# A change to a kernel

A Trainium2 kernel in raw Bass. Each change is traced through the code before it is run; then its result is given, and at the end why.

## The inputs

From the reference program:

~~~python
D_MODEL = 1024
BATCH = 1
SEQ = 256
DEPTH = 2
D_MIX = D_MODEL
D_CONV = D_MIX // 4
D_LRU = D_MIX // 4
D_ATTN = D_MIX // 2
CONV_KERNEL = 31
LRU_HEADS = 4
LRU_HEAD_DIM = D_LRU // LRU_HEADS
LRU_CONV = 4
LRU_C = 8.0
HEAD_DIM = 64
N_Q_HEADS = D_ATTN // HEAD_DIM
N_KV_HEADS = 2
GQA_REP = N_Q_HEADS // N_KV_HEADS
KV_DIM = N_KV_HEADS * HEAD_DIM
WINDOW = 128
BLOCK = 128
REL_BUCKETS = 32
REL_MAX_DIST = 128
D_FF = 2816
ALPHA = (2.0 * DEPTH) ** 0.25
BETA = (8.0 * DEPTH) ** -0.25
LN_EPS = 1e-5
D_IN = 2 * D_CONV + 2 * D_LRU + D_ATTN + 2 * KV_DIM
DEPTH_2 = 1
GRID_W = 64
CTX_LEN = 256
ATT_HEADS = 8
ATT_KV_HEADS = 2
ATT_GROUPS = ATT_HEADS // ATT_KV_HEADS
ATT_DIM = ATT_HEADS * HEAD_DIM
KV_DIM_2 = ATT_KV_HEADS * HEAD_DIM
ROPE_BASE = 10000.0
ATT_SCALE = HEAD_DIM ** -0.5
NEG_INF = -1e30
RWKV_HEADS = 8
RWKV_DIM = RWKV_HEADS * HEAD_DIM
DECAY_LORA = 64
ICL_LORA = 64
GATE_LORA = 128
GN_EPS = 64e-5
N_EXPERTS = 32
TOP_K = 4
D_EXPERT = D_MODEL
SWIGLU_LIMIT = 7.0
def setup_inputs(seed=0):
    out = dict(first_inputs(seed))
    for name, value in second_inputs(seed + 1).items():
        if name != "x":
            out[name + "_2"] = value
    return out
def setup_inputs(seed=0):
    import zlib
    import numpy as np
    out = dict(_drawn_inputs(seed))
    spreads = {}
    factors = {'conv_dw_b': 3.121,
     'conv_ln_b': 4.797,
     'lru_ba': 6.479,
     'lru_bx': 8.0,
     'attn_sinks': 8.0,
     'g_post_ffn_2': 4.015,
     'att_sinks_2': 8.0,
     'w2_f_2': 3.088,
     'ln_x_b_2': 3.653,
     'b_router_2': 2.857,
     'b_gate_up_2': 8.0,
     'b_down_2': 8.0}
    for name, (base, spread) in spreads.items():
        noise = np.random.default_rng([zlib.crc32(name.encode()), seed]).standard_normal(out[name].shape)
        drawn = base * np.exp(spread * noise) if base else spread * noise
        out[name] = jnp.asarray(drawn.astype(out[name].dtype))
    for name, factor in factors.items():
        out[name] = (out[name] * factor).astype(out[name].dtype)
    return out
~~~

## The kernel

This version passes the check below. Parts that the changes do not touch are left out, as marked.

~~~python
from contextlib import ExitStack
import math
import numpy as np
import concourse.bass as bass
from concourse import mybir
F32 = mybir.dt.float32
BF16 = mybir.dt.bfloat16
I32 = mybir.dt.int32
ALU = mybir.AluOpType
ACT = mybir.ActivationFunctionType
AX = mybir.AxisListType
P = 128
T = 256
D = 1024
KD = D // P
LAYERS = 2
F = 2816
FCH = F // 256
TAPS, LTAPS = 31, 4
HEADS = 8
BLK = 2048
RING = 6
ALPHA = (2.0 * LAYERS) ** 0.25
LN_EPS = 1e-5
# ... lines 25 to 27 left out
EXPERTS = 32
CAP = 64
PASSES = T // CAP
EXTRA = 16
CH = 64
# ... lines 33 to 38 stand in the diff
ADA_PART = 6
LAYER_BLOCKS = 2 * FFN_BLOCKS + IN_BLOCKS + OUT_BLOCKS
TURN_BLOCKS = LAYER_BLOCKS + 2 * ADA_PART
# ... lines 42 to 44 left out
ADA0 = LAYERS * LAYER_BLOCKS
PROJ0 = ADA0 + ADA_BLOCKS
# ... lines 47 to 49 left out
BLOCKS = MOE0 + EXPERTS * EXPERT_BLOCKS
# ... lines 51 to 74 left out
def constants():
# ... lines 76 to 113 left out
    slot = np.arange(P) % 64
# ... lines 115 to 118 left out
        both = np.concatenate([strict, incl], 1) * 1.0
# ... lines 120 to 130 left out
def bass_two_blocks(nc, weights, vectors, consts, x_t, ctx_t, moe_bias, out, stop=99):
    ctx = ExitStack()
    with ctx:
        def sb(name, shape, dt=F32):
            return ctx.enter_context(nc.sbuf_tensor(name, shape, dt))
        def sem(name):
            return ctx.enter_context(nc.semaphore(name))
        ps = ctx.enter_context(nc.psum_tensor("ps", [P, 8, 512], F32))
# ... lines 139 to 141 left out
        X = sb("X", [P, KD, T])
        EPS2 = sb("EPS2", [P, 4])
        arena = sb("arena", [P, 30868])
        rel_scratch = nc.dram_tensor("rel_scratch", [HEADS, P, 384], F32, kind="Internal").ap()
        def V(name, i=0, n=None):
            at, m = VEC[name]
            return vec[:, at + i:at + i + (1 if n is None else n)]
        def C(name):
            at, m = CON[name]
            return con[:, at:at + m]
        ident = C("ident")
        def area(start, *shape):
            n = int(np.prod(shape))
            a = arena[:, start:start + n]
            if len(shape) == 1:
                return a, start + n
            names = "abcd"[:len(shape)]
# ... lines 159 to 165 stand in the diff
        U, o = area(o, 14, T)
        YP, o = area(o, 2, TAPS - 1 + T)
# ... lines 168 to 174 left out
        YC, o = area(o, KD, T)
# ... lines 176 to 181 left out
        DN, o = area(o, HEADS, 2)
        LC, o = area(o, 2 * LAYERS)
# ... lines 184 to 196 stand in the diff
        ZR, _ = area(8192, 15, NSEQ, T + 2)
        G, _ = area(15932, 16, T)
# ... lines 199 to 262 left out
        turns = EXPERTS + EXTRA + 1
# ... lines 264 to 295 left out
        T3a, _ = area(22016, 3 * D // 2)
# ... lines 297 to 299 left out
        XT, _ = area(26260, 2, D)
        GR, _ = area(28308, D)
        GB, _ = area(29332, KD, P)
# ... lines 303 to 312 stand in the diff
        score_shifted, exp_ready, prob_ready = sem("score_shifted"), sem("exp_ready"), sem("prob_ready")
        pt_ready, pt_copied = sem("pt_ready"), sem("pt_copied")
        attn_ready, attn_copied = sem("attn_ready"), sem("attn_copied")
        lru_in, lru_gates, lru_acts, lru_m2 = sem("lru_in"), sem("lru_gates"), sem("lru_acts"), sem("lru_m2")
        lru_mult, lru_done = sem("lru_mult"), sem("lru_done")
        conv_ready, cmean_ready, cc_ready, csq_ready = (sem(n) for n in ("conv_ready", "cmean_ready", "cc_ready", "csq_ready"))
        cvar_ready, cstd_ready, cnorm_ready, conv_done = (sem(n) for n in ("cvar_ready", "cstd_ready", "cnorm_ready", "conv_done"))
# ... lines 320 to 356 left out
        LB = [l * TURN_BLOCKS for l in range(LAYERS)]
# ... lines 358 to 368 left out
        def _(sp):
            sp.dma_start(X[:, :, :], x_t).then_inc(x_loaded, 16)
            sp.dma_start(vec[:, :], vectors).then_inc(vec_loaded, 16)
            sp.dma_start(con[:, :], consts).then_inc(con_loaded, 16)
# ... lines 373 to 377 left out
            for b in range(RING, ordered * RING):
                sp.wait_ge(block_used, b - RING + 1)
                sp.dma_start(ring[:, b % RING, :], weights[stored(b), :, :]).then_inc(slot_loaded[b % RING], 16)
            with sp.Fori(ordered, rounds) as r:
                for s in range(RING):
                    sp.wait_ge(block_used, r * RING + (s - RING + 1))
                    sp.dma_start(ring[:, s, :], weights[r * RING + s, :, :]).then_inc(slot_loaded[s], 16)
            for b in range(rounds * RING, nblk):
                sp.wait_ge(block_used, b - RING + 1)
# ... lines 387 to 389 left out
            with sp.If(extra > 0):
                with sp.Fori(0, extra) as t:
                    who = sp.value_load(WHO[0:1, bass.ds(t, 1)], min_val=0, max_val=EXPERTS - 1)
                    for j in range(EXPERT_BLOCKS):
                        b = BLOCKS + j
                        sp.wait_ge(block_used, t * EXPERT_BLOCKS + (b - RING + 1))
# ... lines 396 to 398 left out
        def _(pool):
            pool.wait_ge(rv_ready, 1)
            pool.dma_start(rel_scratch, RV[0:HEADS, :].unsqueeze(1).broadcast_to([HEADS, P, 384])).then_inc(rv_stored, 16)
            pool.wait_ge(rv_stored, 16)
            for h in range(HEADS):
                band = bass.AP(rel_scratch.tensor, h * P * 384 + 127, [[383, P], [1, 256]])
# ... lines 405 to 411 stand in the diff
            nc.gpsimd.memset(TR[:, :, :], 1.0).then_inc(tri_one, 1)
            pool.wait_ge(tri_one, 1)
            nc.gpsimd.affine_select(out=TR[:, :, :], in_=TR[:, :, :], compare_op=ALU.is_gt, fill=0.0, base=0,
# ... lines 415 to 418 left out
        def _(pe):
            mm = nc.tensor.matmul
            def loaded(b):
                if isinstance(b, int):
# ... lines 423 to 430 stand in the diff
                        if which == 0 and J is not None:
                            pe.wait_ge(hidden_ready, J)
                        w = ring[:, s, :].rearrange("p (k n) -> p k n", k=KD)
# ... lines 434 to 474 stand in the diff
                    pe.wait_ge(act_step, ACT_STEP["silc_ready"])
                for some, place in ((range(4), 0), (range(4, 6), 2 * (q % 2))):
                    for i in some:
                        loaded(base + i)
                    for k in range(KD):
                        for i in some:
                            g = i % 4 + place
                            last = mm(ps[32 * g:32 * g + 32, bank, (i // 4) * T:(i // 4 + 1) * T], SILP[:, k, 0:32], W(base + i, KD)[:, k, :],
                                      start=(k == 0), stop=(k == KD - 1))
                            if k == KD - 1:
                                last.then_inc(block_used, 1)
            def mixer(l):
                base = LB[l] + FFN_BLOCKS
                for b in range(IN_BLOCKS):
                    loaded(base + b)
                    if b >= 4:
                        pe.wait_ge(u_copied, l * IN_BLOCKS + b - 3)
                    w = W(base + b, KD)
# ... lines 493 to 498 stand in the diff
                pe.wait_ge(u_copied, (l + 1) * IN_BLOCKS)
                for n in range(2):
                    last = nc.tensor.transpose(ps[:, 4, n * P:(n + 1) * P], U[:, 13, n * P:(n + 1) * P], ident)
                last.then_inc(vt_ready, 1)
                pe.wait_ge(lru_in, l + 1)
                for which in range(2):
# ... lines 505 to 508 left out
                for h in range(HEADS):
                    g, t = divmod(h, 4)
                    if h >= 4:
                        pe.wait_ge(score_read, l * HEADS + h - 3)
# ... lines 513 to 520 left out
                for t in range(2):
                    last = mm(ps[:, 4, 0:T], C("ones_c"), CV[:, t, :], start=(t == 0), stop=(t == 1))
                last.then_inc(cmean_ready, 1)
                pe.wait_ge(csq_ready, l + 1)
# ... lines 525 to 530 stand in the diff
                for q in range(6):
                    if q == 3:
# ... lines 533 to 535 left out
                    for i in range(4):
                        n = 4 * q + i
                        last = nc.tensor.transpose(ps[:, 4 + (q + 1) % 4, i * P:(i + 1) * P], SC[:, n // 3, n % 3, :], ident)
                    last.then_inc(pt_ready, 1)
                pe.wait_ge(pt_copied, (l + 1) * 6)
# ... lines 541 to 547 stand in the diff
                ada_rows(2 * l + 1, 6)
                if l == LAYERS - 1:
                    pe.wait_ge(ada_copied, 2 * LAYERS)
                    turned = ps[:, 7, 0:96].rearrange("p (q i f s) -> p q i f s", q=4, i=6, f=2)
                    picks = ident.rearrange("p (a b e) -> p a b e", a=2, b=2)[:, :, :, 0:2]
                    for f in range(2):
                        for q in range(2 * LAYERS):
                            mm(turned[:, q, 0:4, f, :], ADR[:, q * T + f * P:q * T + (f + 1) * P], picks.rearrange("p a b e -> p (a b) e"),
                               start=True, stop=True)
                        for h in range(2):
# ... lines 558 to 575 stand in the diff
                return slice(hp * 64, hp * 64 + 64)
            def second():
                pe.wait_ge(act_step, ACT_STEP["h_sq"])
                for k in range(KD):
                    last = mm(ps[:, 7, :], C("ones_d"), HSQ[:, k, :, :].rearrange("p s t -> p (s t)"), start=(k == 0), stop=(k == KD - 1))
                last.then_inc(pe_step, 1)
                pe.wait_ge(dve_step, DVE_STEP["h_ready"])
                for b in range(PROJ_BLOCKS):
                    loaded(PROJ0 + b)
                    w = W(PROJ0 + b, KD)
                    for f in range(2):
# ... lines 587 to 591 left out
                        dst = ps[:, c % 8, :].rearrange("p (s t) -> p s t", s=2)
# ... lines 593 to 600 left out
                    if 2 * b + 1 < ZT:
                        last.then_inc(block_used, 1)
                    else:
                        pe.wait_ge(tile_done, PROJ_BLOCKS)
                        pe.sem_inc(block_used, 1)
# ... lines 606 to 652 left out
                for d in range(2):
# ... lines 654 to 662 left out
                    for m in range(4):
# ... lines 664 to 709 left out
                        for x, c in enumerate(pair):
# ... lines 711 to 728 left out
                            for p in range(4):
                                for hp in range(2):
                                    dst = ps[two(hp), 7, p * CH:(p + 1) * CH]
                                    mm(dst, BK[two(hp), 0, p, :], UU[two(hp), p, :], start=True, stop=False)
                                    last = mm(dst, BK[two(hp), 1, p, :], VM[two(hp), c, p, :], start=False, stop=True)
                            if i >= 4:
                                for p in range(4):
                                    for hp in range(2):
                                        dst = ps[two(hp), 6, p * CH:(p + 1) * CH]
# ... lines 738 to 785 left out
            def moe():
# ... lines 787 to 827 left out
                def expert(E):
                    def products(bank, stationary, chooser, column, first):
# ... lines 830 to 832 left out
                        for k in range(KD):
                            for half in range(2):
# ... lines 835 to 839 left out
                                if k % 4 == 3:
                                    last.then_inc(block_used, 1)
# ... lines 842 to 869 left out
                    combine(EXPERTS)
# ... lines 871 to 877 stand in the diff
            for l in range(LAYERS):
                ffn(2 * l, LB[l])
                ln(3 * l)
                mixer(l)
                ln(3 * l + 1)
                ffn(2 * l + 1, LB[l] + FFN_BLOCKS + IN_BLOCKS + 2 * ADA_PART + OUT_BLOCKS)
                ln(3 * l + 2)
# ... lines 885 to 887 left out
        def _(act):
            A = nc.scalar.activation
            def ffn(n, base):
                def silu(used, buf, prev):
                    act.wait_ge(block_used, used)
                    if prev is not None:
                        act.wait_ge(hidden_ready, prev + 1)
                    A(SG[:, buf, :, :].rearrange("p f t -> p (f t)"), ps[:, 4 + buf, :], ACT.Silu).then_inc(silu_ready, 1)
                J0 = n * FCH
                silu(base + 1, J0 % 2, J0 - 1 if n else None)
# ... lines 898 to 908 stand in the diff
                half = slice(64 * (q % 2), 64 * (q % 2) + 64)
                at = 4 * T + (q // 2) * T
                A(ADR[half, at:at + T], ps[half, bank, T:2 * T], ACT.Copy).then_inc(ada_copied, 1)
            def mixer(l):
                for b in range(IN_BLOCKS):
                    act.wait_ge(block_used, LB[l] + FFN_BLOCKS + b + 1)
# ... lines 915 to 917 left out
                    elif b == 2:
                        A(XB[:, :, LTAPS - 1:], src, ACT.Copy).then_inc(u_copied, 1)
                    else:
                        A(U[:, 2 * b:2 * b + 2, :], src, ACT.Copy).then_inc(u_copied, 1)
                act.wait_ge(vt_ready, l + 1)
                A(VT[:, :, :].rearrange("p a b -> p (a b)"), ps[:, 4, 0:2 * P], ACT.Copy).then_inc(vt_copied, 1)
# ... lines 924 to 938 left out
                A(CQ[:, :, :], CV[:, :, :], ACT.Square).then_inc(csq_ready, 1)
                act.wait_ge(cvar_ready, l + 1)
                A(ST[:, 1, 0:T], ps[:, 4, T:2 * T], ACT.Sqrt, bias=EPS2[:, 0:1]).then_inc(cstd_ready, 1)
                act.wait_ge(lru_m2, l + 1)
                A(LR[:, 4, :, :], LR[:, 3, :, :], ACT.Sqrt).then_inc(lru_mult, 1)
                for q in range(6):
                    act.wait_ge(pt_ready, l * 6 + q + 1)
# ... lines 946 to 952 stand in the diff
                    A(ADT[:, :], ps[:, 7, 0:96], ACT.Copy).then_inc(ada_kept, 1)
                act.wait_ge(cnorm_ready, l + 1)
                for t in range(2):
# ... lines 956 to 962 stand in the diff
                last.then_inc(act_step, 1)
                act.wait_ge(pe_step, PE_STEP["h_ms"])
                A(RS[:, :, :].rearrange("p s t -> p (s t)"), ps[:, 7, :], ACT.Sqrt, bias=EPS2[:, 1:2]).then_inc(act_step, 1)
                for c in range(ZT):
                    if c % 2 == 0:
                        act.wait_ge(tile_done, c // 2 + 1)
                    else:
                        act.wait_ge(block_used, PROJ0 + c // 2 + 1)
# ... lines 971 to 974 left out
                    if c < 4:
                        A(QA[:, c, :], src[:, 1, :], ACT.Identity, bias=b).then_inc(z_copied, 1)
                    elif c < 6:
                        A((KA, VA)[c - 4][:, :, :], src, ACT.Identity, bias=b).then_inc(z_copied, 1)
                    elif c < 21:
                        s0 = 0 if 10 <= c < 20 else 1
                        A(ZR[:, c - 6, s0:2, 1:T + 1], src[:, s0:2, :], ACT.Identity, bias=b).then_inc(z_copied, 1)
                    else:
                        A(G[:, c - 21, :], src[:, 1, :], ACT.Sigmoid, bias=b).then_inc(z_copied, 1)
                act.wait_ge(pe_step, PE_STEP["vk_done"])
                A(VK[:, :, :].rearrange("p a b -> p (a b)"), ps[:, 5, :], ACT.Copy).then_inc(act_step, 1)
                for n in range(2):
# ... lines 987 to 989 left out
                    for q in range(8):
# ... lines 991 to 993 left out
                        A(P2[:, q, :, :].rearrange("p a b -> p (a b)"), ps[:, 4 + q % 4, :], ACT.Copy).then_inc(p2_copied, 1)
                    act.wait_ge(at_done, n + 1)
                    A(AT[:, :, n * P:(n + 1) * P], ps[:, 0, :].rearrange("p (a b) -> p a b", a=4), ACT.Copy).then_inc(at_copied, 1)
                act.wait_ge(dve_step, DVE_STEP["kk_raw"])
                A(BF[:, :, :], KK[:, :, :], ACT.Square).then_inc(act_step, 1)
                A(SH[:, 12, :, :], SH[:, 12, :, :], ACT.Tanh).then_inc(act_step, 1)
                act.wait_ge(pe_step, PE_STEP["kk_sum"])
                A(BF[:, :, :], ps[:, 1:5, :], ACT.Sqrt).then_inc(act_step, 1)
                act.wait_ge(pe_step, PE_STEP["vm_done"])
                A(VM[:, :, :, :].rearrange("p (b c) d e -> p b (c d e)", b=4), ps[:, 4:8, :], ACT.Copy).then_inc(act_step, 1)
                for d in range(2):
# ... lines 1005 to 1018 left out
                    for m in range(4):
# ... lines 1020 to 1029 left out
                        for x in range(2):
# ... lines 1031 to 1034 left out
                            A(UU[:, :, :].rearrange("p a b -> p (a b)"), ps[:, 3, 256:512], ACT.Copy).then_inc(uu_ready, 1)
                A(SH[:, 14, 1, :], SH[:, 14, 1, :], ACT.Sigmoid).then_inc(act_step, 1)
                act.wait_ge(dve_step, DVE_STEP["y_centred"])
                A(YQ[:, :, :], YO[:, :, :], ACT.Square).then_inc(act_step, 1)
                act.wait_ge(pe_step, PE_STEP["y_var"])
                A(YQ[:, :, :].rearrange("p (b a) t -> p b (a t)", b=2), ps[:, 2:4, :], ACT.Sqrt, bias=EPS2[:, 2:3]).then_inc(act_step, 1)
                act.wait_ge(block_used, OUT0 + OUT_BLOCKS)
                A(MH[:, :, :].rearrange("p (b a) t -> p b (a t)", a=2), ps[:, 0:4, :], ACT.Square).then_inc(act_step, 1)
                act.wait_ge(pe_step, PE_STEP["mix_ms"])
                A(RS[:, 0, :], ps[:, 4, 0:T], ACT.Sqrt, bias=EPS2[:, 1:2]).then_inc(act_step, 1)
                act.wait_ge(dve_step, DVE_STEP["xm_ready"])
                A(MH[:, :, :], X[:, :, :], ACT.Square).then_inc(act_step, 1)
                act.wait_ge(pe_step, PE_STEP["f_ms"])
                A(RS[:, 1, :], ps[:, 5, 0:T], ACT.Sqrt, bias=EPS2[:, 1:2]).then_inc(act_step, 1)
            def moe():
                act.wait_ge(tok_done, 1)
                A(HT[:, :, :].rearrange("p n d -> p (n d)"), ps[:, 0:4, :].rearrange("p b n -> p (b n)"), ACT.Copy).then_inc(tok_copied, 1)
                act.wait_ge(tok_done, 2)
                A(XT[:, :, :].rearrange("p n d -> p (n d)"), ps[:, 4:8, :].rearrange("p b n -> p (b n)"), ACT.Copy).then_inc(tok_copied, 1)
                act.wait_ge(tok_done, 3)
                A(GR[:, :], ps[:, 1:3, :].rearrange("p b n -> p (b n)"), ACT.Copy).then_inc(tok_copied, 1)
                act.wait_ge(dve_step, DVE_STEP["lg_shift"])
                A(EX[:, :, :], EX[:, :, :], ACT.Exp).then_inc(act_step, 1)
                def tokens(E1):
                    act.wait_ge(gather_done, E1)
                    A(XE[:, :, :].rearrange("p k n -> p (k n)"), ps[:, 2, :], ACT.Copy).then_inc(xe_ready, 1)
                act.sem_inc(yb_ready, 1)
                tokens(1)
                def expert(E, used):
                    for c in range(2):
                        act.wait_ge(clipped, E * 2 + (c + 1))
                        act.wait_ge(glu_done, E * 2 + (c + 1))
                        A(SGM[:, :], TG[:, :], ACT.Sigmoid, scale=1.702).then_inc(sigm_ready, 1)
                        if c == 0:
                            act.wait_ge(pt_turned, E + 1)
                            A(PTE[:, :, :].rearrange("p n s -> p (n s)"), ps[:, 6, 0:2 * P], ACT.Copy).then_inc(pte_ready, 1)
                    tokens(E + 2)
                    act.wait_ge(act_turned, E + 1)
                    A(AT_[:, :, :].rearrange("p k n -> p (k n)"), ps[:, 4, :], ACT.Copy).then_inc(actt_ready, 1)
                    act.wait_ge(block_used, used + EXPERT_BLOCKS)
                    A(YBE[:, :], ps[:, 5, :], ACT.Copy).then_inc(yb_ready, 1)
# ... lines 1076 to 1083 left out
                for n in range(2):
                    last = A(SS[:, n:n + 1], SS[:, n:n + 1], ACT.Sqrt, bias=EPS2[:, 1:2], scale=1.0 / D)
                last.then_inc(act_step, 1)
# ... lines 1087 to 1104 stand in the diff
        def _(dve):
            v = nc.vector
            chain = [0]
            def link(ins):
                chain[0] += 1
                ins.then_inc(dve_chain, 1)
                dve.wait_ge(dve_chain, chain[0])
            acc8 = ps[:, 0:4, :].rearrange("p b (a t) -> p (b a) t", a=2)
            def ffn(n, base):
                def hidden(J1, buf, used):
                    dve.wait_ge(silu_ready, J1)
                    dve.wait_ge(block_used, used)
                    v.tensor_tensor(HF[:, buf, :, :].rearrange("p f t -> p (f t)"), ps[:, 6 + buf, :],
                                    SG[:, buf, :, :].rearrange("p f t -> p (f t)"), ALU.mult).then_inc(hidden_ready, 1)
                J0 = n * FCH
                hidden(J0 + 1, J0 % 2, base + 2)
# ... lines 1121 to 1142 stand in the diff
                for j in range(TAPS):
                    for t in range(2):
                        w = V(f"dw_w{l}", t * TAPS + j)
                        if j == 0:
                            last = v.tensor_scalar(CV[:, t, :], YP[:, t, 0:T], w, V(f"dw_b{l}", t), ALU.mult, ALU.add)
# ... lines 1148 to 1150 left out
                dve.sem_inc(conv_ready, 1)
                dve.wait_ge(u_copied, l * IN_BLOCKS + 3)
# ... lines 1153 to 1160 left out
                dve.sem_inc(lru_in, 1)
                dve.wait_ge(bias_loaded, 16 * 2 * HEADS)
                for h in range(HEADS):
                    dve.wait_ge(score_ready, l * HEADS + h + 1)
                    v.scalar_tensor_tensor(out=SC[:, h, :, :].rearrange("p a b -> p (a b)"), in0=ps[:, h % 4, 0:3 * P], scalar=0.125,
                                           in1=BT[:, h, :, :].rearrange("p a b -> p (a b)"),
                                           op0=ALU.mult, op1=ALU.add).then_inc(score_read, 1)
                dve.wait_ge(score_read, (l + 1) * HEADS)
# ... lines 1169 to 1175 left out
                v.tensor_tensor(SC[:, :, :, :].rearrange("p h a b -> p (h a) b"), SC[:, :, :, :].rearrange("p h a b -> p (h a) b"),
                                MM[:, :, :].rearrange("p h a -> p (h a)").unsqueeze(2).broadcast_to([P, HEADS * 3, P]),
                                ALU.subtract).then_inc(score_shifted, 1)
                dve.wait_ge(cmean_ready, l + 1)
                link(v.tensor_copy(ST[:, 2, 0:T], ps[:, 4, 0:T]))
                v.tensor_tensor(CV[:, :, :], CV[:, :, :], ST[:, 2, 0:T].unsqueeze(1).broadcast_to([P, 2, T]), ALU.subtract).then_inc(cc_ready, 1)
# ... lines 1182 to 1200 left out
                v.tensor_tensor(YC[:, 2:4, :], LR[:, 6, :, :], LR[:, 7, :, :], ALU.mult).then_inc(lru_done, 1)
                dve.wait_ge(cstd_ready, l + 1)
                link(v.reciprocal(ST[:, 3, 0:T], ST[:, 1, 0:T]))
# ... lines 1204 to 1210 stand in the diff
                v.memset(RESET[:, :, 0:1], 0.0)
                dve.wait_ge(ada_kept, 1)
                link(v.tensor_tensor(ADA[:, :, :], ADT[:, :].rearrange("p (c s) -> p c s", s=2),
                                     V("b_ada", 0, 48).unsqueeze(2).broadcast_to([P, 48, 2]), ALU.add))
                for s_ in range(2):
                    link(v.scalar_tensor_tensor(out=GS[:, :, s_], in0=ADA[:, 8:16, s_], scalar=1.0, in1=V("g_pre_mix", 0, 8), op0=ALU.add, op1=ALU.mult))
                link(v.tensor_tensor(GP, ADA[:, 16:24, 1], V("g_post_mix", 0, 8), ALU.mult))
# ... lines 1218 to 1228 left out
                for t in range(5):
                    src, dst = (QA[:, t, :], QR[:, t, :]) if t < 4 else (KA[:, 1, :], KR[:, 1, :])
# ... lines 1231 to 1234 left out
                for c in range(15):
                    s0 = 0 if 4 <= c < 14 else 1
                    z = ZR[:, c, s0:2, :]
                    dst = SH[:, c, s0:2, :]
# ... lines 1239 to 1243 left out
                for n in range(2):
# ... lines 1245 to 1257 left out
                    v.tensor_tensor(s3, s3, MX.unsqueeze(2).broadcast_to([P, HEADS, 512]), ALU.subtract).then_inc(s2_shifted, 1)
# ... lines 1259 to 1262 left out
                    v.tensor_tensor(s3, s3, DN2.unsqueeze(2).broadcast_to([P, HEADS, 512]), ALU.mult).then_inc(s2_prob, 1)
# ... lines 1264 to 1273 left out
                for d in range(2):
# ... lines 1275 to 1317 left out
                    for m in range(4):
# ... lines 1319 to 1347 left out
                        for x in range(2):
# ... lines 1349 to 1352 left out
                            if i >= 4:
                                dst = YO_at(c)
# ... lines 1355 to 1402 left out
            def moe():
# ... lines 1404 to 1486 left out
                dve.sem_inc(extra_ready, 1)
                def expert(E, used):
                    dve.wait_ge(block_used, used)
                    select(SELD, E, seld_ready)
                    for c in range(2):
                        dve.wait_ge(block_used, used + (4 * c + 4))
# ... lines 1493 to 1515 left out
                for n in range(2):
                    v.tensor_tensor_reduce(out=HT[:, n, :], in0=YT[:, n, :], in1=YT[:, n, :], scale=1.0, scalar=0.0, op0=ALU.mult, op1=ALU.add, accum_out=SS[:, n:n + 1]).then_inc(y_sum, 1)
                dve.wait_ge(y_sum, 2)
                dve.sem_inc(dve_step, 1)
# ... lines 1520 to 1525 left out
            v.memset(EPS2[:, 0:1], LN_EPS)
            v.memset(EPS2[:, 1:2], RMS_EPS)
            v.memset(EPS2[:, 2:3], GN_EPS)
            v.memset(YP[:, :, 0:TAPS - 1], 0.0)
# ... lines 1530 to 1537 stand in the diff
            link(v.tensor_tensor(LT[:, 2, :], LT[:, 2, :], LT[:, 1, :], ALU.mult))
            link(v.tensor_tensor(LT[:, 3, :], LT[:, 2, :], LT[:, 2, :], ALU.mult))
# ... lines 1540 to 1544 left out
            link(v.tensor_scalar(LT[:, 5, :], V("lam", 0, 2 * LAYERS), -1.0, 0.0, ALU.mult, ALU.max))
            link(v.scalar_tensor_tensor(out=LT[:, 5, :], in0=LT[:, 4, :], scalar=2.0, in1=LT[:, 5, :], op0=ALU.mult, op1=ALU.add))
            link(v.tensor_scalar(LC[:, :], LT[:, 5, :], -8.0, None, ALU.mult))
            link(v.tensor_scalar(LN_[:, :], LT[:, 5, :], 8.0, None, ALU.mult))
            dve.wait_ge(rel_ready, 1)
# ... lines 1550 to 1560 stand in the diff
    f = {k: np.asarray(v) for k, v in inputs.items()}
    def cols(a):
        a = np.ascontiguousarray(a).reshape(-1, P)
        return a.T
    def rows(a):
        a = np.asarray(a).reshape(1, -1)
        return np.broadcast_to(a, (P, a.shape[1]))
# ... lines 1568 to 1591 left out
        for which, w in ((0, f["lru_wa"][l]), (1, f["lru_wx"][l])):
# ... lines 1593 to 1601 left out
    W = np.zeros((BLOCKS, P, BLK), np.float32)
# ... lines 1603 to 1630 left out
    bias = np.concatenate([b, b, b], 0)
# ... lines 1632 to 1683 left out
~~~

## The check

Each version is built for the chip and then run in the instruction-level simulator with its race detector on. The run must end, and the outputs must be finite and agree with the reference within bounds. A version can fail by a data race, a semaphore race, a deadlock, NaN or inf, wrong values, a read of memory that it has not written, or a refusal by the build. The simulator fills memory that was never written with NaN and refuses most reads of bytes that still belong to an earlier tile.

## Change 1, to the kernel above

~~~diff
--- before.py
+++ after.py
@@ -33,6 +33,7 @@
 NSEQ = 2
 ZT = 37
 FFN_BLOCKS = 3 * FCH
+LN_ACT, LN_DVE = 12, 4
 IN_BLOCKS = 7
 OUT_BLOCKS = 4
 ADA_BLOCKS = 24
@@ -159,7 +160,7 @@
             return a.rearrange("p (" + " ".join(names) + ") -> p " + " ".join(names),
                                **{k: s for k, s in zip(names[1:], shape[1:])}), start + n
         o = 0
-        XS, o = area(o, KD, T)
+        XH, o = area(o, 2, D)
         ST, o = area(o, 4, 512)
         SG, o = area(o, 2, 2, T)
         HF, o = area(o, 2, 2, T)
@@ -184,13 +185,15 @@
         LN_, o = area(o, 2 * LAYERS)
         LT, o = area(o, 6, 2 * LAYERS)
         RV, o = area(o, 384)
-        ZERO, o = area(o, 640)
+        RES, o = area(o, 2, P)
+        BS, o = area(o, 2, 2, 6)
+        MV, o = area(o, 2, 2)
+        SD, o = area(o, 4)
+        RD, o = area(o, 2)
         ADR, o = area(o, 6 * T)
         ADT, o = area(o, 96)
         first_end = o
         assert o <= 30868
-        zero16 = ZERO[:, :].bitcast(BF16)
-        zl, zr = zero16[:, 0:P], zero16[:, P:P + 512]
         H, _ = area(0, KD, NSEQ, T)
         HSQ, _ = area(4096, KD, NSEQ, T)
         SH, _ = area(0, 15, NSEQ, T)
@@ -303,10 +306,10 @@
         slot_loaded = [sem(f"slot_loaded{i}") for i in range(RING)]
         block_used = sem("block_used")
         vec_loaded, con_loaded, x_loaded = sem("vec_loaded"), sem("con_loaded"), sem("x_loaded")
-        zero_ready = sem("zero_ready")
+        pads_zeroed, res_ready = sem("pads_zeroed"), sem("res_ready")
         silu_ready, hidden_ready = sem("silu_ready"), sem("hidden_ready")
-        sum_ready, mean_ready, centred, squared = (sem(n) for n in ("sum_ready", "mean_ready", "centred", "squared"))
-        var_ready, std_ready, x_ready = sem("var_ready"), sem("std_ready"), sem("x_ready")
+        acc_half, var_ready, std_ready = sem("acc_half"), sem("var_ready"), sem("std_ready")
+        xh_ready, xt_done, xa_ready, xd_ready = (sem(n) for n in ("xh_ready", "xt_done", "xa_ready", "xd_ready"))
         u_copied = sem("u_copied")
         vt_ready, vt_copied = sem("vt_ready"), sem("vt_copied")
         score_ready, score_read = sem("score_ready"), sem("score_read")
@@ -405,7 +408,8 @@
                 own = bass.AP(rel_scratch.tensor, h * P * 384 + 127 + P, [[383, P], [1, P]])
                 pool.dma_start(BT[:, h, 0, :], own).then_inc(bias_loaded, 16)
                 pool.dma_start(BT[:, h, 1:3, :].rearrange("p a b -> p (a b)"), band).then_inc(bias_loaded, 16)
-            pool.wait_ge(x_ready, 6)
+            pool.wait_ge(xa_ready, 6 * LN_ACT)
+            pool.wait_ge(xd_ready, 6 * LN_DVE)
             pool.dma_start(H[:, :, 0, :], ctx_t).then_inc(ctx_loaded, 16)
             pool.wait_ge(dve_step, DVE_STEP["f_ready"])
             pool.dma_start(BR[0:96, :], moe_bias).then_inc(bias_in, 16)
@@ -423,8 +427,21 @@
                     pe.wait_ge(slot_loaded[b % RING], 16 * (b // RING + 1))
             def W(b, k):
                 return ring[:, b % RING, :].rearrange("p (k n) -> p k n", k=k)
+            def x_column(m, k):
+                if m == 0:
+                    return
+                h, j = divmod(k, 4)
+                if j < 2:
+                    pe.wait_ge(xa_ready, (m - 1) * LN_ACT + KD + 2 * h + j + 1)
+                else:
+                    pe.wait_ge(xd_ready, (m - 1) * LN_DVE + 2 * h + j - 1)
+            def residual(which, halves):
+                for n in halves:
+                    for k in range(KD):
+                        mm(ps[:, 2 * n + k // 4, (k % 4) * P:(k % 4 + 1) * P], X[:, k, n * P:(n + 1) * P], RES[:, which, :],
+                           start=(k % 4 == 0), stop=False, skip_group_check=True)
             def ffn(n, base):
-                def chunk_gate_up(slot, turns, J, buf):
+                def chunk_gate_up(slot, turns, J, buf, m=None):
                     for which in range(2):
                         s = (slot + which) % RING
                         pe.wait_ge(slot_loaded[s], turns[which])
@@ -434,41 +451,43 @@
                         dst = ps[:, 4 + 2 * which + buf, :].rearrange("p (f t) -> p f t", f=2)
                         for f in range(2):
                             for k in range(KD):
+                                if m is not None and which == 0 and f == 0:
+                                    x_column(m, k)
                                 last = mm(dst[:, f, :], w[:, k, f * P:(f + 1) * P], X[:, k, :],
                                           start=(k == 0), stop=(k == KD - 1))
                         last.then_inc(block_used, 1)
-                def chunk_down(slot, turn, J1, buf):
+                def chunk_down(slot, turn, J1, buf, ends=False):
                     pe.wait_ge(slot_loaded[slot % RING], turn)
                     pe.wait_ge(hidden_ready, J1 + 1)
                     w = ring[:, slot % RING, :].rearrange("p (f n) -> p f n", f=2)
-                    for f in range(2):
-                        for d in range(KD):
-                            last = mm(acc8[:, d, :], w[:, f, d * P:(d + 1) * P], HF[:, buf, f, :],
-                                      start=False, stop=False, skip_group_check=True)
+                    for half in range(2):
+                        for f in range(2):
+                            for c in range(2):
+                                last = mm(ps[:, 2 * half + c, :], HF[:, buf, f, half * P:(half + 1) * P], w[:, f, c * 512:(c + 1) * 512],
+                                          start=False, stop=False, skip_group_check=True)
+                        if ends and half == 0:
+                            last.then_inc(acc_half, 1)
                     last.then_inc(block_used, 1)
-                for b in range(4):
-                    mm(ps[:, b, :], zl, zr, start=True, stop=False, skip_group_check=True)
                 J0 = n * FCH
+                m = 3 * (n // 2) + 2 * (n % 2)
                 def turn(b):
                     return 16 * (b // RING + 1)
-                chunk_gate_up(base, [turn(base), turn(base + 1)], J0 if n else None, J0 % 2)
+                chunk_gate_up(base, [turn(base), turn(base + 1)], J0 if n else None, J0 % 2, m)
+                residual(0, range(2))
                 with pe.Fori(0, (FCH - 1) // 2) as i:
                     for h in range(2):
                         b = base + 2 + 3 * h
                         chunk_gate_up(b, [i * 16 + turn(b), i * 16 + turn(b + 1)], i * 2 + (J0 + 1 + h), (J0 + 1 + h) % 2)
                         chunk_down(b + 2, i * 16 + turn(b + 2), i * 2 + (J0 + 1 + h), (J0 + h) % 2)
-                chunk_down(base + 2 + 3 * (FCH - 1), turn(base + 2 + 3 * (FCH - 1)), J0 + FCH, (J0 + FCH - 1) % 2)
+                chunk_down(base + 2 + 3 * (FCH - 1), turn(base + 2 + 3 * (FCH - 1)), J0 + FCH, (J0 + FCH - 1) % 2, True)
             acc8 = ps[:, 0:4, :].rearrange("p b (a t) -> p (b a) t", a=2)
             def ln(m):
-                pe.wait_ge(sum_ready, m + 1)
-                for k in range(KD):
-                    last = mm(ps[:, 4, 0:T], C("ones_d"), X[:, k, :], start=(k == 0), stop=(k == KD - 1))
-                last.then_inc(mean_ready, 1)
-                pe.wait_ge(squared, m + 1)
-                for k in range(KD):
-                    last = mm(ps[:, 5, 0:T], C("ones_d"), XS[:, k, :], start=(k == 0), stop=(k == KD - 1))
-                last.then_inc(var_ready, 1)
-                pe.wait_ge(x_ready, m + 1)
+                for n in range(2):
+                    for h in range(2):
+                        pe.wait_ge(xh_ready, 4 * m + 2 * n + h + 1)
+                        for j in range(4):
+                            last = nc.tensor.transpose(ps[:, 2 * n + h, j * P:(j + 1) * P], XH[:, n, (4 * h + j) * P:(4 * h + j + 1) * P], ident)
+                        last.then_inc(xt_done, 1)
             def ada_rows(q, bank):
                 base = LB[q // 2] + FFN_BLOCKS + IN_BLOCKS + (q % 2) * ADA_PART
                 if q == 0:
@@ -493,6 +512,8 @@
                     dst = ps[:, 4 + b % 4, :].rearrange("p (f t) -> p f t", f=2)
                     for f in range(2):
                         for k in range(KD):
+                            if b == 0 and f == 0:
+                                x_column(3 * l + 1, k)
                             last = mm(dst[:, f, :], w[:, k, f * P:(f + 1) * P], X[:, k, :],
                                       start=(k == 0), stop=(k == KD - 1))
                     last.then_inc(block_used, 1)
@@ -525,6 +546,8 @@
                 for t in range(2):
                     last = mm(ps[:, 4, T:2 * T], C("ones_c"), CQ[:, t, :], start=(t == 0), stop=(t == 1))
                 last.then_inc(cvar_ready, 1)
+                pe.wait_ge(score_read, (l + 1) * HEADS)
+                residual(1, range(2))
                 pe.wait_ge(prob_ready, l + 1)
                 pe.wait_ge(lru_acts, l + 1)
                 pe.wait_ge(ada_copied, 2 * l + 1)
@@ -541,7 +564,7 @@
                 for h in range(HEADS):
                     g, t = divmod(h, 4)
                     for n in range(2):
-                        dst = ps[g * 64:g * 64 + 64, t // 2, (t % 2) * T + n * P:(t % 2) * T + (n + 1) * P]
+                        dst = ps[g * 64:g * 64 + 64, 4 + t // 2, (t % 2) * T + n * P:(t % 2) * T + (n + 1) * P]
                         for j in range(n + 1):
                             last = mm(dst, VT[:, j, g * 64:g * 64 + 64], PT[:, h, n + j, :], start=(j == 0), stop=(j == n))
                 last.then_inc(attn_ready, 1)
@@ -558,18 +581,30 @@
                             last = mm(turned[:, 2 * h:2 * h + 2, 4:6, f, :], ADR[:, (4 + h) * T + f * P:(4 + h) * T + (f + 1) * P], picks,
                                       start=True, stop=True)
                     last.then_inc(ada_turned, 1)
-                pe.wait_ge(attn_copied, l + 1)
-                pe.wait_ge(lru_done, l + 1)
-                pe.wait_ge(conv_done, l + 1)
                 base += IN_BLOCKS + 2 * ADA_PART
+                def out_columns(k, n, ends=False):
+                    for b in range(OUT_BLOCKS):
+                        last = mm(ps[:, 2 * n + b // 2, (b % 2) * 256:(b % 2 + 1) * 256], YC[:, k, n * P:(n + 1) * P], W(base + b, KD)[:, k, :],
+                                  start=False, stop=False, skip_group_check=True)
+                        if ends:
+                            last.then_inc(block_used, 1)
+                    return last
                 for b in range(OUT_BLOCKS):
                     loaded(base + b)
-                    w = W(base + b, KD)
-                    for f in range(2):
-                        for k in range(KD):
-                            last = mm(acc8[:, 2 * b + f, :], w[:, k, f * P:(f + 1) * P], YC[:, k, :],
-                                      start=(k == 0), stop=(k == KD - 1))
-                    last.then_inc(block_used, 1)
+                pe.wait_ge(lru_done, l + 1)
+                for k in (2, 3):
+                    for n in range(2):
+                        out_columns(k, n)
+                pe.wait_ge(conv_done, l + 1)
+                for k in (0, 1):
+                    for n in range(2):
+                        out_columns(k, n)
+                pe.wait_ge(attn_copied, l + 1)
+                for n in range(2):
+                    for k in range(4, KD):
+                        last = out_columns(k, n, n == 1 and k == KD - 1)
+                    if n == 0:
+                        last.then_inc(acc_half, 1)
             def order(d):
                 return list(range(8)) if d == 0 else [3, 2, 1, 0, 7, 6, 5, 4]
             def two(hp):
@@ -871,7 +906,7 @@
             pe.wait_ge(x_loaded, 16)
             pe.wait_ge(vec_loaded, 16)
             pe.wait_ge(con_loaded, 16)
-            pe.wait_ge(zero_ready, 1)
+            pe.wait_ge(res_ready, 1)
             mm(ps[0:HEADS, 7, 0:P], V("rel_bias", 0, HEADS)[0:32, :], C("bucket")[0:32, :],
                start=True, stop=True).then_inc(rel_ready, 1)
             pe.wait_ge(rv_ready, 1)
@@ -898,11 +933,17 @@
                 with act.Fori(0, (FCH - 1) // 2) as i:
                     for h in range(2):
                         silu(i * 6 + (base + 3 + 3 * h), (J0 + 1 + h) % 2, i * 2 + (J0 + h))
-            def ln(m):
-                act.wait_ge(centred, m + 1)
-                A(XS[:, :, :], X[:, :, :], ACT.Square).then_inc(squared, 1)
-                act.wait_ge(var_ready, m + 1)
-                A(ST[:, 0, 0:T], ps[:, 5, 0:T], ACT.Sqrt, bias=EPS2[:, 0:1]).then_inc(std_ready, 1)
+            def ln(m, eps):
+                for n in range(2):
+                    act.wait_ge(var_ready, 2 * m + n + 1)
+                    A(SD[:, n:n + 1], MV[:, n, 1:2], ACT.Sqrt, bias=EPS2[:, eps:eps + 1]).then_inc(std_ready, 1)
+                for n in range(2):
+                    for h in range(2):
+                        act.wait_ge(xt_done, 4 * m + 2 * n + h + 1)
+                        for j in range(2 if n else 4):
+                            k = 4 * h + j
+                            A(X[:, k, n * P:(n + 1) * P], ps[:, 2 * n + h, j * P:(j + 1) * P], ACT.Identity,
+                              scale=V("ln_g", m * KD + k), bias=V("ln_b", m * KD + k)).then_inc(xa_ready, 1)
             def keep_ada(q, bank):
                 act.wait_ge(block_used, LB[q // 2] + FFN_BLOCKS + IN_BLOCKS + (q % 2 + 1) * ADA_PART)
                 A(ADR[:, q * T:(q + 1) * T], ps[:, bank, 0:T], ACT.Copy)
@@ -946,7 +987,7 @@
                     A(PT[:, :, :, :].rearrange("p h a b -> p (h a b)")[:, q * 512:(q + 1) * 512], ps[:, 4 + (q + 1) % 4, :],
                       ACT.Copy).then_inc(pt_copied, 1)
                 act.wait_ge(attn_ready, l + 1)
-                A(YC[:, 4:8, :].rearrange("p (b a) t -> p b (a t)", a=2), ps[:, 0:2, :], ACT.Copy).then_inc(attn_copied, 1)
+                A(YC[:, 4:8, :].rearrange("p (b a) t -> p b (a t)", a=2), ps[:, 4:6, :], ACT.Copy).then_inc(attn_copied, 1)
                 keep_ada(2 * l + 1, 6)
                 if l == LAYERS - 1:
                     act.wait_ge(ada_turned, 1)
@@ -956,7 +997,8 @@
                     last = A(YC[:, t, :], CV[:, t, :], ACT.Silu, scale=V(f"cln_g{l}", t), bias=V(f"cln_b{l}", t))
                 last.then_inc(conv_done, 1)
             def second():
-                act.wait_ge(x_ready, 6)
+                act.wait_ge(xa_ready, 6 * LN_ACT)
+                act.wait_ge(xd_ready, 6 * LN_DVE)
                 act.wait_ge(ctx_loaded, 16)
                 for s_, src in enumerate((H[:, :, 0, :], X[:, :, :])):
                     last = A(HSQ[:, :, s_, :], src, ACT.Square)
@@ -1087,18 +1129,18 @@
             act.wait_ge(vec_loaded, 16)
             act.wait_ge(silp_zeroed, 1)
             A(SILP[:, :, 0:2], V("c", 0, 16).rearrange("p (k s) -> p k s", s=2), ACT.Silu).then_inc(act_step, 1)
-            act.wait_ge(zero_ready, 1)
+            act.wait_ge(pads_zeroed, 1)
             A(LT[:, 0, :], V("lam", 0, 2 * LAYERS), ACT.Abs).then_inc(lam_abs, 1)
             act.wait_ge(lam_abs, 1)
             A(LT[:, 1, :], LT[:, 0, :], ACT.Exp, scale=-1.0).then_inc(lam_exp, 1)
             act.wait_ge(lam_exp, 1)
             for l in range(LAYERS):
                 ffn(2 * l, LB[l])
-                ln(3 * l)
+                ln(3 * l, 3)
                 mixer(l)
-                ln(3 * l + 1)
+                ln(3 * l + 1, 0)
                 ffn(2 * l + 1, LB[l] + FFN_BLOCKS + IN_BLOCKS + 2 * ADA_PART + OUT_BLOCKS)
-                ln(3 * l + 2)
+                ln(3 * l + 2, 3)
             second()
             moe()
         @block.vector
@@ -1121,22 +1163,26 @@
                 with dve.Fori(0, (FCH - 1) // 2) as i:
                     for h in range(2):
                         hidden(i * 2 + (J0 + 2 + h), (J0 + 1 + h) % 2, i * 6 + (base + 4 + 3 * h))
-            def ln(m, scale, used):
-                dve.wait_ge(block_used, used)
-                link(v.tensor_scalar(XS[:, :, :], acc8, scale, None, ALU.mult))
-                v.scalar_tensor_tensor(out=X[:, :, :], in0=X[:, :, :], scalar=ALPHA, in1=XS[:, :, :],
-                                       op0=ALU.mult, op1=ALU.add).then_inc(sum_ready, 1)
-                dve.wait_ge(mean_ready, m + 1)
-                link(v.tensor_copy(ST[:, 2, 0:T], ps[:, 4, 0:T]))
-                v.tensor_tensor(X[:, :, :], X[:, :, :], ST[:, 2, 0:T].unsqueeze(1).broadcast_to([P, KD, T]),
-                                ALU.subtract).then_inc(centred, 1)
-                dve.wait_ge(std_ready, m + 1)
-                link(v.reciprocal(ST[:, 3, 0:T], ST[:, 0, 0:T]))
-                dve.wait_ge(squared, m + 1)
-                link(v.tensor_tensor(X[:, :, :], X[:, :, :], ST[:, 3, 0:T].unsqueeze(1).broadcast_to([P, KD, T]), ALU.mult))
-                for k in range(KD):
-                    last = v.tensor_scalar(X[:, k, :], X[:, k, :], V("ln_g", m * KD + k), V("ln_b", m * KD + k), ALU.mult, ALU.add)
-                last.then_inc(x_ready, 1)
+            def ln(m, used):
+                for n in range(2):
+                    if n == 0:
+                        dve.wait_ge(acc_half, m + 1)
+                    else:
+                        dve.wait_ge(block_used, used)
+                    v.bn_stats(BS[:, n, 0, :], ps[:, 2 * n, :])
+                    link(v.bn_stats(BS[:, n, 1, :], ps[:, 2 * n + 1, :]))
+                    v.bn_aggr(MV[:, n, :], BS[:, n, :, :]).then_inc(var_ready, 1)
+                    dve.wait_ge(std_ready, 2 * m + n + 1)
+                    link(v.reciprocal(RD[:, n:n + 1], SD[:, n:n + 1]))
+                    for h in range(2):
+                        v.tensor_scalar(XH[:, n, h * 512:(h + 1) * 512], ps[:, 2 * n + h, :], MV[:, n, 0:1], RD[:, n:n + 1],
+                                        ALU.subtract, ALU.mult).then_inc(xh_ready, 1)
+                for h in range(2):
+                    dve.wait_ge(xt_done, 4 * m + 2 + h + 1)
+                    for j in range(2, 4):
+                        k = 4 * h + j
+                        v.tensor_scalar(X[:, k, P:2 * P], ps[:, 2 + h, j * P:(j + 1) * P], V("ln_g", m * KD + k), V("ln_b", m * KD + k),
+                                        ALU.mult, ALU.add).then_inc(xd_ready, 1)
             def mixer(l):
                 dve.wait_ge(u_copied, l * IN_BLOCKS + 2)
                 link(v.tensor_tensor(YP[:, :, TAPS - 1:], U[:, 0:2, :], U[:, 2:4, :], ALU.mult))
@@ -1204,7 +1250,8 @@
                 v.tensor_tensor(CV[:, :, :], CV[:, :, :], ST[:, 3, 0:T].unsqueeze(1).broadcast_to([P, 2, T]), ALU.mult).then_inc(cnorm_ready, 1)
             dve.sem_inc(hidden_ready, 1)
             def second():
-                dve.wait_ge(x_ready, 6)
+                dve.wait_ge(xa_ready, 6 * LN_ACT)
+                dve.wait_ge(xd_ready, 6 * LN_DVE)
                 v.memset(ZR[:, :, :, 0:1], 0.0)
                 v.memset(ZR[:, :, :, T + 1:T + 2], 0.0).then_inc(dve_step, 1)
                 link(v.memset(RESET[:, :, :], 1.0))
@@ -1530,8 +1577,11 @@
             v.memset(XB[:, :, 0:LTAPS - 1], 0.0)
             v.memset(RV[0:HEADS, :], NEG)
             v.memset(SILP[:, :, 0:32], 0.0).then_inc(silp_zeroed, 1)
-            link(v.memset(ZERO[:, :], 0.0))
-            dve.sem_inc(zero_ready, 1)
+            v.memset(EPS2[:, 3:4], 4.0 * LN_EPS).then_inc(pads_zeroed, 1)
+            dve.wait_ge(con_loaded, 16)
+            for which in range(2):
+                last = v.tensor_scalar(RES[:, which, :], ident, (2.0 * ALPHA, ALPHA)[which], None, ALU.mult)
+            last.then_inc(res_ready, 1)
             dve.wait_ge(lam_exp, 1)
             link(v.tensor_scalar(LT[:, 2, :], LT[:, 1, :], 2.0, None, ALU.add))
             link(v.reciprocal(LT[:, 2, :], LT[:, 2, :]))
@@ -1550,11 +1600,11 @@
             v.tensor_copy(RV[0:HEADS, P:2 * P], ps[0:HEADS, 7, 0:P]).then_inc(rv_ready, 1)
             for l in range(LAYERS):
                 ffn(2 * l, LB[l])
-                ln(3 * l, 0.5, LB[l] + FFN_BLOCKS)
+                ln(3 * l, LB[l] + FFN_BLOCKS)
                 mixer(l)
-                ln(3 * l + 1, 1.0, LB[l] + FFN_BLOCKS + IN_BLOCKS + 2 * ADA_PART + OUT_BLOCKS)
+                ln(3 * l + 1, LB[l] + FFN_BLOCKS + IN_BLOCKS + 2 * ADA_PART + OUT_BLOCKS)
                 ffn(2 * l + 1, LB[l] + FFN_BLOCKS + IN_BLOCKS + 2 * ADA_PART + OUT_BLOCKS)
-                ln(3 * l + 2, 0.5, LB[l + 1] if l + 1 < LAYERS else PROJ0)
+                ln(3 * l + 2, LB[l + 1] if l + 1 < LAYERS else PROJ0)
             second()
             moe()
 def _lay_out(inputs):
~~~

### Trace

1. The diff, hunk by hunk.
- `LN_ACT, LN_DVE = 12, 4`.
- Arena: `XS` becomes `XH` (2, 1024). `ZERO` gives way to `RES`, `BS`, `MV`, `SD`, `RD`.
- Semaphores: eight names leave and nine enter.
- pool, ACT and DVE `second`: wait on `xa_ready` and `xd_ready`.
- PE `ffn`: `x_column`, `residual`, token-major down products in banks 0 to 3, `acc_half`.
- PE `ln`: sixteen transposes into banks 0 to 3.
- PE `mixer`: `x_column`, `residual(1)`, attention in banks 4 and 5, `out_columns`.
- ACT `ln`: `SD`, then X writes. The attention copy reads `ps[:, 4:6, :]`.
- DVE `ln`: bn_stats, bn_aggr, `XH`, four X writes. Setup: EPS2 column 3, RES.

2. Space. `XH` is 2*1024 = 2048 words, equal to `XS` (8*256). RES 256 + BS 24 + MV 4 + SD 4 + RD 2 = 290 against 640, so the layout shrinks by 350. Only ADR and ADT move, down by at most 350 words. Does a second-phase buffer now cover ADT before DVE reads it? The ZR memsets come first, and ZR ends at 8192+7740 = 15932. Visible first-phase buffers such as U reach 9728 before YC, BT, SC and PT are placed, and several area lines are left out. `RESET` is placed in omitted lines. No printed line shows an overlap; this stays a small residue.

3. Setup. `EPS2[:, 3:4]` is written with `pads_zeroed`, the last of DVE's opening memsets there, and ACT waits on it before any Sqrt. RES reads `ident` after `con_loaded`. Its second write carries `res_ready`, and PE waits for it before `ffn`. Later DVE uses of YP, XB and RV come after several `link` waits, which cover the lost link on ZERO. EPS2 has 4 columns.

4. Arithmetic. The old ffn norm used ALPHA*X + 0.5*acc with eps. The new one uses 2*ALPHA*X + acc with 4*eps, the same normalised value. `ln(3*l, 3)` and `ln(3*l + 2, 3)` take the 4*eps column, while `ln(3*l + 1, 0)` takes plain eps with `RES[:, 1]` = ALPHA. These match.

5. Residual product. Stationary X[:, k, 128 tokens] and moving scaled identity give [token, feature] in bank 2n + k//4, columns (k%4)*128. `start` is true at k = 0 and 4, once per bank. By the Trainium skill's PSUM page that clears the whole bank's bits; k = 1 to 3 then find clear bits and overwrite. After k = 7 every column is written, so later products with `start=False` add. No further start falls in banks 0 to 3 before the norm: gate and up use 4 to 7.

6. Down product. `HF[:, buf, f, half*P:...]` is [128 hidden, 128 tokens], and w[:, f, c*512:...] is [128 hidden, 512]. Output bank 2*half+c takes exactly 512 fp32, one bank. Feature c*512 agrees with k//4 = c in step 5. Out projection: b = 3 goes to bank 2n+1, columns 256 to 511, features 768 to 1023, the weight block's own columns.

7. Accumulator handover. In the final `chunk_down`, half 0 ends with `acc_half`, and half 1 writes only banks 2 and 3 while DVE reads 0 and 1. Each norm gets one increment: ffn 1, mixer 1, so norm m waits m+1. For n = 1 the wait is `block_used`: the last mm in ffn, or the four mms at n = 1, k = 7 in the mixer. The tensor engine completes matmuls in program order by the Trainium skill's TensorE page, so these cover the earlier ones. Each out block is released at its last use. Four blocks held in six slots need only `block_used` base-2 for the last load; the blocks before base have all been released. No cycle.

8. DVE norm. BS chunks are 6 values each for 512 inputs, the second linked, then bn_aggr reads both. MV goes to ACT through `var_ready` 2m+n+1; SD returns through `std_ready`. `reciprocal` is linked before RD is used. Both pointer scalars are fp32, and only one tensor input is in PSUM. Does ACT's wait for both variances before evacuating block? DVE at n = 1 needs `block_used` and `std_ready`, neither dependent on the evacuation, so it closes.

9. Transposes. PE waits `xh_ready` 4m+2n+h+1, incremented after DVE has read bank 2n+h. Transposes then overwrite that bank while DVE reads another. `XH` is rewritten in the next norm after DVE has waited for `xt_done` 4m+4, the last transpose.

10. X counts. ACT makes 4+4+2+2 = 12 increments, DVE 4. At m = 1: k = 0 waits xa 9, k = 1 xa 10, k = 2 xd 1, k = 3 xd 2, k = 4 xa 11, k = 5 xa 12, k = 6 xd 3, k = 7 xd 4. Token half 0 of every k is within the first 8 ACT increments, already covered at k = 0. ffn m values are 0, 2, 3, 5, and the mixers take 1 and 4. After k = 7 all banks 0 to 3 are free, so the residual and scores may write. ACT and DVE write X only after `xt_done`, which follows every PE read of X.

11. Mixer residual. It writes banks 0 to 3 after `score_read` (l+1)*8, so all score reads are complete. Could the LRU gate outputs sit there? Those lines are left out. Scores already overwrite banks 0 to 3 before the printed `lru_acts` wait, whereas that wait guards the probability transposes in banks 5, 6, 7, 4. The gates elsewhere are consistent with this.

12. Attention banks 4 and 5. Among the readers were the convolution mean and root and the probability copies. PE waits `pt_copied` (l+1)*6. ACT's Sqrt of bank 4 precedes those copies, and DVE's mean read precedes `cc_ready`, on which the squares depend. The attention copy reads 4:6. The next ffn writes banks 4 to 7 after xa increments that follow that copy and `keep_ada` on ACT.

13. Shared bank reads. In the n = 1 part, ACT reads columns 0 to 255 of bank 2+h while DVE reads columns 256 to 511, both released by the same `xt_done`. Does anything order them? No line does. The Trainium skill's PSUM page states that ScalarE and VectorE reads of one bank and quadrant at once raise a collision on silicon. As data, two reads do not conflict; whether the race detector counts a read pair is not shown. This is a real hardware fault and a possible B.

14. Second phase. H covers XH and ST. pool waits 72 and 24, after the last transposes and X writes. HSQ covers SG and HF, whose last readers precede `acc_half` and `block_used`. Banks 0 to 3 are next written by projections after `h_ready`, which follows DVE's waits. New names such as `RD` or `BS` could be rebound in omitted lines; nothing printed shows it.

15. Weighing. Counts, banks, layouts and scales close. The riskiest new access is the paired ACT and DVE read of banks 2 and 3. Its columns are disjoint, X is completed by `x_column`, and only a detector that flags read pairs would stop it. The forecast is a pass, with B next.

Verdict before the run: it passes the check (chance of passing: 77 in 100).

### Result

The version failed with a data race.

~~~text
PsumBankConflict: PSUM bank conflict (core 0): Activation READ(ps) and the earlier DVE READ(ps) both use PSUM bank 2, partitions 0-31, and nothing orders them: the earlier instruction is DVE instruction #62 and engine Activation is only synchronized with DVE instructions through #59.
Prior Instruction I-8194 : DVE TensorScalarPtr out=[dt.float32@X_set+896:[[2048, 128], [1, 128]]] in=[dt.float32@ps_set+1408:[[4096, 128], [1, 128]], dt.float32@vec_set+3:[[3343, 128], [1, 1]], dt.float32@vec_set+51:[[3343, 128], [1, 1]]] op0=AluOpType.mult reverse0=False op1=AluOpType.add reverse1=False apply_transpose=False is_tensor_scalar_addr=False is_scalar_tensor_tensor=False is_tensor_tensor_scan=False negate_second_output=False  update:S[xd_ready]++1
Current Instruction I-7217 : ACT Activation wait:S[xt_done]>=3 out=[dt.float32@X_set+128:[[2048, 128], [1, 128]]] in=[dt.float32@ps_set+1024:[[4096, 128], [1, 128]], dt.float32@vec_set+48:[[3343, 128], [1, 1]], dt.float32@vec_set:[[3343, 128], [1, 1]], 0] func=ActivationFunctionType.Identity  update:S[xa_ready]++1
~~~

## Trying a fix

Step 13 found it: with n = 1, `xt_done` >= 3 releases DVE instruction #62 (column 3, `ps_set+1408`) and the Activation read for column 0 (`ps_set+1024`), both in bank 2. A repair must give each of banks 2 and 3 one reader; bank 3 has the same split.

~~~diff
--- before.py
+++ after.py
@@ -432,8 +432,8 @@
                     return
                 h, j = divmod(k, 4)
-                if j < 2:
-                    pe.wait_ge(xa_ready, (m - 1) * LN_ACT + KD + 2 * h + j + 1)
+                if h == 0:
+                    pe.wait_ge(xa_ready, (m - 1) * LN_ACT + KD + j + 1)
                 else:
-                    pe.wait_ge(xd_ready, (m - 1) * LN_DVE + 2 * h + j - 1)
+                    pe.wait_ge(xd_ready, (m - 1) * LN_DVE + j + 1)
             def residual(which, halves):
                 for n in halves:
@@ -939,7 +939,7 @@
                     A(SD[:, n:n + 1], MV[:, n, 1:2], ACT.Sqrt, bias=EPS2[:, eps:eps + 1]).then_inc(std_ready, 1)
                 for n in range(2):
-                    for h in range(2):
+                    for h in range(2 - n):
                         act.wait_ge(xt_done, 4 * m + 2 * n + h + 1)
-                        for j in range(2 if n else 4):
+                        for j in range(4):
                             k = 4 * h + j
                             A(X[:, k, n * P:(n + 1) * P], ps[:, 2 * n + h, j * P:(j + 1) * P], ACT.Identity,
@@ -1178,10 +1178,9 @@
                         v.tensor_scalar(XH[:, n, h * 512:(h + 1) * 512], ps[:, 2 * n + h, :], MV[:, n, 0:1], RD[:, n:n + 1],
                                         ALU.subtract, ALU.mult).then_inc(xh_ready, 1)
-                for h in range(2):
-                    dve.wait_ge(xt_done, 4 * m + 2 + h + 1)
-                    for j in range(2, 4):
-                        k = 4 * h + j
-                        v.tensor_scalar(X[:, k, P:2 * P], ps[:, 2 + h, j * P:(j + 1) * P], V("ln_g", m * KD + k), V("ln_b", m * KD + k),
-                                        ALU.mult, ALU.add).then_inc(xd_ready, 1)
+                dve.wait_ge(xt_done, 4 * m + 4)
+                for j in range(4):
+                    k = 4 + j
+                    v.tensor_scalar(X[:, k, P:2 * P], ps[:, 3, j * P:(j + 1) * P], V("ln_g", m * KD + k), V("ln_b", m * KD + k),
+                                    ALU.mult, ALU.add).then_inc(xd_ready, 1)
             def mixer(l):
                 dve.wait_ge(u_copied, l * IN_BLOCKS + 2)
~~~

For n = 1 ACT now reads only bank 2 and DVE only bank 3. The counts stay 12 and 4: `x_column` waits xa 9 to 12 for columns 0 to 3, then xd 1 to 4 for columns 4 to 7. DVE still waits for the last transpose before `XH` is rewritten. The remaining risk is a second fault hidden so far, in the mixer's residual against left-out readers of banks 0 to 3 or in the moved `ADT`. Chance of passing: 80 in 100.

The patched version passed the check.

The run confirms that one reader per bank cures the fault; the patched version was not run on a chip. "A repair must give each of banks 2 and 3 one reader" is too strong: a semaphore between the two reads would also order them. "DVE only bank 3" holds for the X writes: its statistics and `XH` still read bank 2, before ACT. DVE gives up starting its X writes at the third transpose group.

## Why change 1 failed

The rule that decides the case is stated by the Trainium skill's PSUM page and enforced by the check: two engines must not use one bank and quadrant together, even for two reads of disjoint columns. A common wait on PE orders neither reader behind the other.

Before the change, DVE alone read `acc8` in the norm and applied gain and bias in SBUF, while ACT read only `ps[:, 5, 0:T]`.

A chip could fail too, where the two reads overlap in time: that page measured ScalarE-read against VectorE-read as `PSUM_COLLISION`, with mostly wrong data for colliding readers. This kernel on a chip is not run.

The trace in hindsight. Step 13 reached the exact pair and found that nothing orders it, then set it aside: "whether the race detector counts a read pair is not shown". Step 15 ranked it below a pass, on the hope that only a detector that flags read pairs would stop it. The page that step 13 cites counts reads against reads, disjoint columns included, and the check runs with its race detector on. That was enough for a forecast of failure.

Step 11 rests in part on left-out lines, since no gate output is printed; the run of the patched version showed no conflict there. Step 1 says that "eight names leave and nine enter", but `var_ready` and `std_ready` stand on both sides of the diff, so six semaphores leave and seven enter; nothing later rests on that count. The recounts in steps 2 and 10 (350 words; 12 and 4 increments) hold, and the patched version keeps both totals in step 10. The trace named no second fault, and the run of the patched version showed none.

To carry over. When a change divides the evacuation of PSUM between ScalarE and VectorE, list the bank and quadrant of each access between their semaphores. An unordered pair in the same bank and quadrant is a failure, even if both only read and their columns are disjoint.
